# A change to a kernel

A Trainium2 kernel in raw Bass. Each change is traced through the code before it is run; then its result is given, and at the end why.

## The inputs

From the reference program:

~~~python
D_MODEL = 2048
BATCH = 1
SEQ = 256
DEPTH = 1
N_META = 16
EPS = 1e-6
HG_HEADS = 8
HG_KDIM = 128
HG_VDIM = 128
HG_WIDTH_K = HG_HEADS * HG_KDIM
HG_WIDTH_V = HG_HEADS * HG_VDIM
HG_CHUNK = 64
AT_HEADS = 8
AT_HDIM = 128
AT_WIDTH = AT_HEADS * AT_HDIM
IDX_HEADS = 16
IDX_HDIM = 64
IDX_TOPK_MAX = 256
Q_BLOCK = 128
D_FF = 5632
CONV_W = 3
IN_SIZES = (HG_WIDTH_K, HG_WIDTH_K, HG_WIDTH_V, HG_WIDTH_V,
            AT_WIDTH, AT_WIDTH, AT_WIDTH,
            IDX_HEADS * IDX_HDIM, IDX_HDIM, IDX_HEADS,
            D_MODEL, D_MODEL)
D_IN = sum(IN_SIZES)
kernel_name = "hgrn2_dsa_gated_hybrid_block"
_drawn_inputs = setup_inputs
def setup_inputs(seed: int = 0) -> dict:
    key = jax.random.key(seed)
    ks = jax.random.split(key, 20)
    nrm = jax.random.normal
    f32 = jnp.float32
    def gain(k, shape):
        return 1.0 + 0.02 * nrm(k, shape, f32)
    return {
        "x": nrm(ks[0], (BATCH, SEQ, D_MODEL), f32),
        "meta_tokens": nrm(ks[1], (N_META, D_MODEL), f32),
        "attn_norm_w": gain(ks[2], (DEPTH, D_MODEL)),
        "w_in": nrm(ks[3], (DEPTH, D_MODEL, D_IN), f32) * D_MODEL ** -0.5,
        "hgrn_lb_logits": 0.5 * nrm(ks[4], (DEPTH + 1, HG_WIDTH_K), f32),
        "hgrn_norm_w": gain(ks[5], (DEPTH, HG_VDIM)),
        "idx_k_norm_w": gain(ks[6], (DEPTH, IDX_HDIM)),
        "w_branch_hgrn": nrm(ks[7], (DEPTH, HG_WIDTH_V, D_MODEL), f32) * HG_WIDTH_V ** -0.5,
        "w_branch_dsa": nrm(ks[8], (DEPTH, AT_WIDTH, D_MODEL), f32) * AT_WIDTH ** -0.5,
        "w_out": nrm(ks[9], (DEPTH, D_MODEL, D_MODEL), f32) * D_MODEL ** -0.5,
        "ffn_norm_w": gain(ks[10], (DEPTH, D_MODEL)),
        "w_ffn_gate": nrm(ks[11], (DEPTH, D_MODEL, D_FF), f32) * D_MODEL ** -0.5,
        "w_ffn_up": nrm(ks[12], (DEPTH, D_MODEL, D_FF), f32) * D_MODEL ** -0.5,
        "ffn_conv_w": nrm(ks[13], (DEPTH, CONV_W, D_FF), f32) * CONV_W ** -0.5,
        "ffn_conv_b": 0.01 * nrm(ks[14], (DEPTH, D_FF), f32),
        "w_ffn_down": nrm(ks[15], (DEPTH, D_FF, D_MODEL), f32) * D_FF ** -0.5,
        "final_norm_w": gain(ks[16], (D_MODEL,)),
    }
def setup_inputs(seed=0):
    import zlib
    import numpy as np
    out = dict(_drawn_inputs(seed))
    spreads = {}
    factors = {'attn_norm_w': 2.87,
     'hgrn_lb_logits': 2.773,
     'hgrn_norm_w': 6.902,
     'idx_k_norm_w': 3.861,
     'ffn_norm_w': 3.937,
     'ffn_conv_b': 28.5,
     'final_norm_w': 8.42}
    for name, (base, spread) in spreads.items():
        noise = np.random.default_rng([zlib.crc32(name.encode()), seed]).standard_normal(out[name].shape)
        drawn = base * np.exp(spread * noise) if base else spread * noise
        out[name] = __import__('jax').numpy.asarray(drawn.astype(out[name].dtype))
    for name, factor in factors.items():
        out[name] = (out[name] * factor).astype(out[name].dtype)
    return out
~~~

## The kernel

This version passes the check below. Parts that the changes do not touch are left out, as marked.

~~~python
from contextlib import ExitStack
import concourse.bass as bass
from concourse import mybir
F32 = mybir.dt.float32
F32R = mybir.dt.float32r
ACT = mybir.ActivationFunctionType
ALU = mybir.AluOpType
AX = mybir.AxisListType
ds = bass.ds
P = 128
D = 2048
KT = D // P
META, SEQ = 16, 256
T = META + SEQ
T0 = META - 2
TQ = T - T0
HEADS = 8
FF = 5632
FT = FF // P
FH = FT // 2
CH = 16
NC = T // CH
IDXH = 16
TOPK = 64
EPS = 1e-6
SCALE = float(P) ** -0.5
BIG = 2.0 ** 100
FUTURE = -2.0 ** 126
TAKEN = -2.0 ** 127
U_IQ = 0
U_KI = U_IQ + 8
U_QFI = U_KI + 2
U_GATE = U_QFI + 24
U_ATT = U_GATE + 32
U_G = U_ATT + 24
U_MERGE = U_G + 8
U_OUT = U_MERGE + 16
U_FF = U_OUT + 16
U_DOWN = U_FF + 2 * FH
U_FF2 = U_DOWN + FH
U_DOWN2 = U_FF2 + 2 * FH
U_END = U_DOWN2 + FH
C_HQ, C_HG, C_AQ, C_IQ, C_IK, C_IW, C_GA, C_GB = 0, 3072, 4096, 7168, 8192, 8256, 8272, 10320
V_ATTN, V_FFN, V_LB0, V_LB1, V_HGN, V_IDXK, V_CB = 0, 16, 32, 40, 48, 49, 50
V_A = 94
V_C0, V_C1, V_B = 0, 44, 88
V_C2, V_C = 0, 44
UPDATE_BANKS = (3, 4, 6, 7)
ZB = HEADS * T * 4
class Steps:
    def __init__(self, sem):
        self.sem, self.base, self.per, self.i, self.j = sem, 0, 0, None, 0
    def enter(self, i, per):
        self.base, self.i, self.per, self.j = self.base + self.j, i, per, 0
    def leave(self, times):
        assert self.j == self.per, (self.j, self.per)
        self.base, self.i, self.j = self.base + self.per * times, None, 0
    def value(self):
        return self.base + self.j if self.i is None else self.i * self.per + (self.base + self.j)
    def link(self, eng, ins):
        ins.then_inc(self.sem, 1)
        self.j += 1
        eng.wait_ge(self.sem, self.value())
def hybrid_block(nc, x, meta_tokens, attn_norm_w, w_in, hgrn_lb_logits, hgrn_norm_w, idx_k_norm_w,
# ... lines 65 to 67 left out
    with ctx:
        SLAB = 212832
        ctx.enter_context(nc.sbuf_tensor("slab", [P, SLAB // 4], F32))
        ORIGIN = 16512
        def at(name, offset, shape, dt=F32):
            size = 4
            for n in shape[1:]:
                size *= n
            assert offset + size <= SLAB, (name, offset + size)
            return nc.alloc_sbuf_tensor_at(name, shape, dt, offset=ORIGIN + offset, align_bytes=8)
        raw = [at(f"raw{i}", 16384 * i, [P, KT, 256]) for i in range(2)]
        raw_b = [t[:].rearrange("p (b k) c -> p b k c", b=2) for t in raw]
        raw_d = [t[:].rearrange("p (a g) c -> p a (g c)", a=4) for t in raw]
        w_hi = [at(f"w_hi{i}", 32768 + 8192 * i, [P, KT, P], F32R) for i in range(4)]
        w_lo = [at(f"w_lo{i}", 65536 + 8192 * i, [P, KT, P], F32R) for i in range(4)]
        down_hi, down_lo = ([t[:].rearrange("p (a g) c -> p a (g c)", a=4) for t in w] for w in (w_hi, w_lo))
        UA = 98304
        u_hi = at("u_hi", UA, [P, KT, T], F32R)
        u_lo = at("u_lo", UA + 17408, [P, KT, T], F32R)
        m_hi = at("m_hi", UA, [P, KT, TQ], F32R)
        m_lo = at("m_lo", UA + 17408, [P, KT, TQ], F32R)
        R = [133120 + ZB * j for j in range(9)]
        BIAS = R[8]
        STG = BIAS + 2304
        CON = STG + 4112
        x_tok = [at(f"x_tok{i}", R[0] + 8192 * i, [P, D]) for i in range(3)]
        junk = at("junk", R[0] + 24576, [P, D])
        vec_rows = at("vec_rows", R[7], [P, 3, P])
        z_qf = at("z_qf", R[0], [P, 2 * HEADS, T])
        z_q, z_k = z_qf[:, 0:HEADS, :], z_qf[:, HEADS:2 * HEADS, :]
        z_v = at("z_v", R[2], [P, HEADS, T])
        band = at("band", R[3], [P, HEADS, T])
# ... lines 100 to 125 left out
        p_keys = at("p_keys", R[7] + 3712, [P, 2, SEQ])
        p_meta = at("p_meta", R[7] + 5760, [CH, TQ])
        probs2 = at("probs2", R[7] + 6792, [2, CH])
        stat = at("stat", R[7] + 6880, [P, 12])
        ya_hi = at("ya_hi", R[4], [P, HEADS, TQ], F32R)
        ya_lo = at("ya_lo", R[5], [P, HEADS, TQ], F32R)
        z_g = at("z_g", R[3], [P, HEADS, TQ])
        o_sq = at("o_sq", R[0], [P, HEADS, TQ])
        o_rs = at("o_rs", R[1], [P, HEADS, TQ])
        yh_hi = at("yh_hi", R[0], [P, HEADS, TQ], F32R)
        yh_lo = at("yh_lo", R[1], [P, HEADS, TQ], F32R)
        gates = [at(f"gates{a}", R[6] + 2064 * a, [P, 2, TQ]) for a in range(4)]
        h_res = at("h_res", R[0], [P, KT, TQ])
        x_st = [at(f"x_st{a}", R[3] + 3072 * a, [P, 3, 256]) for a in range(2)]
        h_sq = at("h_sq", R[7], [P, TQ])
        ssq = at("ssq", R[7] + 1032, [P, TQ])
        h_rs = at("h_rs", R[7] + 2064, [P, TQ])
        u_tmp = [at(f"u_tmp{a}", R[5] + 1032 * a, [P, TQ]) for a in range(4)]
        hid_hi = at("hid_hi", R[0] + 16512, [P, FH, SEQ], F32R)
        hid_lo = at("hid_lo", R[0] + 39040, [P, FH, SEQ], F32R)
        conv = [at(f"conv{a}", R[7] + 5184 + 1024 * a, [P, SEQ]) for a in range(2)]
        h_tok = [at(f"h_tok{c}", R[0] + 8256 * c, [P, 2, D // 2]) for c in range(2)]
        fin_row = at("fin_row", UA, [P, D])
        f_scr = [at(f"f_scr{a}", UA + 8192 + 2048 * a, [P, 512]) for a in range(2)]
        f_acc = at("f_acc", R[7] + 7232, [P, 2, 4])
        f_ss = at("f_ss", R[7] + 7264, [P, 2])
        f_rs = at("f_rs", R[7] + 7272, [P, 2])
        bias = at("bias", BIAS, [P, 2, T])
        bias2 = at("bias2", BIAS + 2176, [2, CH])
        ident = at("ident", CON, [P, P])
        ones = at("ones", CON + 512, [P, P])
        onehot = at("onehot", CON + 1024, [P, 31])
        vec_a = at("vec_a", CON + 1152, [P, V_A])
        vec_b = at("vec_b", CON + 1536, [P, V_B])
        vec_c = at("vec_c", CON + 1888, [P, V_C])
        eps = at("eps", CON + 2144, [P, 1])
# ... lines 162 to 167 left out
        ps = [ctx.enter_context(nc.psum_tensor(f"ps{i}", [P, 512], F32)) for i in range(8)]
        gate_spill = nc.dram_tensor("gate_spill", (P, 2 * KT, TQ), F32).ap()
        def sem(name):
            return ctx.enter_context(nc.semaphore(name))
        landed = [sem("landed0"), sem("landed1")]
        hi_ready = sem("hi_ready")
        lo_ready = sem("lo_ready")
# ... lines 175 to 177 left out
        merge_free = sem("merge_free")
        out_free = sem("out_free")
# ... lines 180 to 253 left out
        m_sum = sem("m_sum")
        mh_ready = sem("mh_ready")
        m_ready = sem("m_ready")
        x_st_in = [sem("x_st_in0"), sem("x_st_in1")]
        xt_turned = sem("xt_turned")
        xt_ready = sem("xt_ready")
        ssq_ready = sem("ssq_ready")
        ssq_sum = sem("ssq_sum")
        h_std = sem("h_std")
        u2_ready = sem("u2_ready")
        u2h_ready = sem("u2h_ready")
        u2l_ready = sem("u2l_ready")
        conv_ready = sem("conv_ready")
        silu_ready = sem("silu_ready")
        hid_ready = sem("hid_ready")
        hidh_ready = sem("hidh_ready")
        hidl_ready = sem("hidl_ready")
        rows_done = sem("rows_done")
        fin_in = sem("fin_in")
# ... lines 273 to 291 left out
        N_PANELS = U_END // 2
# ... lines 293 to 295 left out
        def down_at(j, i):
            q = 4 * (j // 2) + i
            return q // FH, q % FH
        def down_bank(half, chunk, u, t):
            return 4 * ((chunk + half + 1) % 2) + 2 * t + u
        def chunk_cols(c, t, u):
            return h_tok[c][:, t, :].rearrange("p (g u c) -> p u g c", u=2, c=P)[:, u, :, :]
        @block.sync
        def _(sp):
# ... lines 305 to 314 left out
            for half in range(2):
                sp.dma_start(vec_rows[V_IDXK:V_IDXK + 1, 0, 64 * half:64 * half + 64],
                             idx_k_norm_w).then_inc(vec_in, 16)
            def load(p, slot, source, guarded=True):
                if guarded:
                    sp.wait_ge(lo_ready, 2 * p - 2)
                sp.dma_start(raw[slot][:], source).then_inc(landed[slot], 16)
            def columns(first, count, source, c0):
                with sp.Fori(0, count // 2) as i:
                    for b in range(2):
                        load(2 * i + (first + b), (first + b) % 2, source[:, :, ds(512 * i + (c0 + 256 * b), 256)])
# ... lines 326 to 328 left out
            p = U_KI // 2
            sp.wait_ge(lo_ready, 2 * p - 2)
            for c, src, n in ((0, C_IK, 64), (64, C_IK, 64), (128, C_IW, 16)):
                sp.dma_start(raw[p % 2][:, :, c:c + n], w_cols[:, :, src:src + n]).then_inc(landed[p % 2], 16)
# ... lines 333 to 414 left out
            def stage(c, slot):
                tok = ds(c * CH, CH)
                pool.tensor_copy(kv_st[slot][:, 0, :, 0:CH], z_k[:, :, tok]).then_inc(staged, 1)
                pool.tensor_copy(kv_st[slot][:, 1, :, 0:CH], z_v[:, :, tok]).then_inc(staged, 1)
                if isinstance(c, int) and c == 0:
                    pool.wait_ge(spilled[0], 16 * 16)
                    pool.wait_ge(spilled[1], 16 * 16)
                pool.tensor_copy(q_st[slot][:], z_q[:, :, tok]).then_inc(staged, 1)
                if isinstance(c, int) and c == 0:
                    pool.wait_ge(band_spread, 64)
                pool.tensor_copy(a_st[slot][:], band[:, :, tok]).then_inc(staged, 1)
# ... lines 426 to 433 left out
            def stage_head(h):
                for n in range(3):
                    pool.tensor_copy(qkv_st[:, n, :], z_att[:, ds(h + 8 * n, 1), :].rearrange("p a t -> p (a t)"))\
                        .then_inc(qkv_staged, 1)
# ... lines 438 to 443 left out
            def gate_pair(n, slot):
                pool.dma_start(gates[slot][:], gate_spill[:, :, :].rearrange("p (g k) t -> p g k t", g=2)
                               [:, :, n, :]).then_inc(gate_in[slot], 16)
# ... lines 447 to 455 left out
            def x_panel(slot, cols):
                pool.dma_start(x_st[slot][:, 1:3, :], x_rows[:, :, cols]).then_inc(x_st_in[slot], 16)
                pool.dma_start(x_st[slot][0:META, 0, :], meta_tokens[:, cols]).then_inc(x_st_in[slot], 16)
            def squares(n, tile, last=False):
                pool.wait_ge(out_free, n + 3)
                src = h_res[:, tile, :].rearrange("p a t -> p (a t)")
                ins = pool.tensor_tensor(h_sq[:], src, src, ALU.mult)
                if last:
                    ins.then_inc(ssq_ready, 1)
                else:
                    steps.link(pool, ins)
                    steps.link(pool, pool.tensor_tensor(ssq[:], ssq[:], h_sq[:], ALU.add))
# ... lines 468 to 484 left out
        def _(pe):
            mm = nc.tensor.matmul
            def products(acc, s, ks, mov_hi, mov_lo, wk=None, first=0, last=KT - 1):
                for k in ks:
                    mm(acc, w_hi[s][:, k, :], mov_hi(k), start=(k == first), stop=False)
                    mm(acc, w_hi[s][:, k, :], mov_lo(k), start=False, stop=False)
                    ins = mm(acc, w_lo[s][:, k, :], mov_hi(k), start=False, stop=(k == last))
                return ins
            def tokens(t0, hi=u_hi, lo=u_lo, end=T):
                return lambda k: hi[:, k, t0:end], lambda k: lo[:, k, t0:end]
            def project(n, s, bank, t0, parts=((0, KT),), between=()):
                pe.wait_ge(lo_ready, n + 1)
                for q, (a, b) in enumerate(parts):
                    ins = products(ps[bank][:, 0:T - t0], s, range(a, b), *tokens(t0))
                    if q == len(parts) - 1:
                        ins.then_inc(projected, 1)
                    if q < len(between):
                        between[q]()
# ... lines 503 to 509 left out
            def first_units(n, ks):
                for k in ks:
                    pe.wait_ge(lo_ready, n + 1)
                    pe.wait_ge(ul_ready, k + 1)
                    ins = products(ps[n][:, 0:TQ], n, (k,), *tokens(T0))
                    if k == KT - 1:
                        ins.then_inc(projected, 1)
# ... lines 517 to 537 left out
            def key_squares():
                pe.wait_ge(key_sq, 1)
                mm(ps[2][:, 0:T], ones[:], k_sq[:], start=True, stop=True).then_inc(key_sum, 1)
# ... lines 541 to 579 left out
            def turn(slot, h0, st, col=0):
                pe.wait_ge(staged, st - 2)
                pe.wait_ge(band_taken, 5)
                for n in range(2):
                    ins = nc.tensor.transpose(ps[2][:, P * (n + col):P * (n + col) + P],
                                              kv_st[slot][:, n, h0:h0 + 4, :].rearrange("p h t -> p (h t)"), ident[:])
                ins.then_inc(turned, 1)
# ... lines 587 to 602 left out
            def half_chunk(i, k):
                c = k // 2
                return 16 * i + k, c % 2, 4 * (k % 2), 32 * i + 4 * (c + 1)
# ... lines 606 to 624 left out
            for h in range(HEADS):
                if h >= 6:
                    pe.wait_ge(o_std, h - 5)
                mm(ps[2 + h % 6][:, 0:TQ], ones[:], o_sq[:, h, :], start=True, stop=True).then_inc(o_sum, 1)
            pe.wait_ge(o_std, HEADS)
            with pe.Fori(0, 2) as i:
                for u in range(4):
# ... lines 632 to 638 left out
                    mm(ps[4][0:2, T:T + CH], qkv_st[:, 0, T0:META], qkv_st[:, 1, 0:CH],
                       start=True, stop=True).then_inc(logits, 1)
                    def turn_p(i=i, u=u):
                        pe.wait_ge(p_ready, 4 * i + (u + 1))
                        pe.wait_ge(v_copied, 8 * i + 2 * (u + 1))
                        for t in range(2):
                            nc.tensor.transpose(ps[7][0:CH, 2 + P * t:2 + P * t + P], probs[:, t, 0:META], ident[:])
                            for m in range(2):
                                nc.tensor.transpose(ps[6][:, SEQ * m + P * t:SEQ * m + P * t + P],
                                                    probs[:, t, META + P * m:META + P * m + P], ident[:])
                        nc.tensor.transpose(ps[7][0:CH, 0:2], probs2[:], ident[0:2, 0:2]).then_inc(p_turned, 1)
                    def values(i=i, u=u):
                        pe.wait_ge(p_copied, 8 * i + 2 * (u + 1))
                        pe.wait_ge(ya_ready, 4 * i + (u + 1))
                        mm(ps[2][:, 0:TQ], v_keys[0:CH, 0, :], p_meta[:], start=True, stop=False)
                        mm(ps[2][:, 2:TQ], v_keys[:, 1, :], p_keys[:, 0, :], start=False, stop=False)
                        mm(ps[2][:, 2:TQ], v_keys[:, 2, :], p_keys[:, 1, :], start=False, stop=True)\
                            .then_inc(pv_done, 1)
# ... lines 657 to 659 left out
            def attention_part(n, u):
                products(ps[2 * (u % 2) + 1][:, 0:TQ], n % 4, range(8, 15), lambda k: ya_hi[:, k - 8, :],
                         lambda k: ya_lo[:, k - 8, :], first=8)
                if n == U_MERGE:
                    pe.wait_ge(ya_ready, 9)
                products(ps[2 * (u % 2) + 1][:, 0:TQ], n % 4, (15,), lambda k: ya_hi[:, k - 8, :],
                         lambda k: ya_lo[:, k - 8, :], first=8)
            def hgrn_part(n, u):
                for k in range(8):
                    if n == U_MERGE:
                        pe.wait_ge(yh_ready, k + 1)
                    ins = products(ps[2 * (u % 2)][:, 0:TQ], n % 4, (k,), lambda k: yh_hi[:, k, :],
                                   lambda k: yh_lo[:, k, :], last=7)
                ins.then_inc(projected, 1)
            pe.wait_ge(z_free, U_MERGE - 32 + 2)
            pe.wait_ge(ya_ready, 8)
            pe.wait_ge(lo_ready, U_MERGE + 1)
            attention_part(U_MERGE, 0)
            pe.wait_ge(lo_ready, U_MERGE + 2)
            attention_part(U_MERGE + 1, 1)
            hgrn_part(U_MERGE, 0)
            hgrn_part(U_MERGE + 1, 1)
            for n in (U_MERGE + 2, U_MERGE + 3):
                pe.wait_ge(lo_ready, n + 1)
                pe.wait_ge(merge_free, n - U_MERGE + 1)
                attention_part(n, n - U_MERGE)
                hgrn_part(n, n - U_MERGE)
            with pe.Fori(0, 3) as i:
                for u in range(4):
                    n = U_MERGE + 4 + u
                    pe.wait_ge(lo_ready, 4 * i + (n + 1))
                    pe.wait_ge(merge_free, 4 * i + (u + 5))
                    attention_part(n, u)
                    hgrn_part(n, u)
            pe.wait_ge(merge_free, 17)
            pe.wait_ge(m_ready, 14)
            with pe.Fori(0, 4) as i:
                for u in range(4):
                    n = U_OUT + u
                    if u % 2 == 0:
                        pe.wait_ge(x_st_in[u // 2], 32 * i + 32)
                    pe.wait_ge(out_free, 4 * i + (u + 1))
                    bank = 4 + u % 2
                    for t in range(2):
                        nc.tensor.transpose(ps[bank][:, META + P * t:META + P * t + P],
                                            x_st[u // 2][:, 1 + t, P * (u % 2):P * (u % 2) + P], ident[:])
                    nc.tensor.transpose(ps[bank][:, 0:META], x_st[u // 2][0:META, 0, P * (u % 2):P * (u % 2) + P],
                                        ident[0:META, 0:META]).then_inc(xt_turned, 1)
                    pe.wait_ge(lo_ready, 4 * i + (n + 1))
                    for k in range(KT):
                        if u == 0 and k >= 14:
                            pe.wait_ge(m_ready, k + 1)
                        ins = products(ps[u % 2][:, 0:TQ], n % 4, (k,), lambda k: m_hi[:, k, :], lambda k: m_lo[:, k, :])
                    ins.then_inc(projected, 1)
            pe.wait_ge(ssq_ready, 1)
            mm(ps[6][:, 0:TQ], ones[:], ssq[:], start=True, stop=False)
            pe.wait_ge(ssq_ready, 2)
            mm(ps[6][:, 0:TQ], ones[:], h_sq[:], start=False, stop=True).then_inc(ssq_sum, 1)
            for half, (u_ff, u_down) in enumerate(((U_FF, U_DOWN), (U_FF2, U_DOWN2))):
                def gate_up(u, ks, half=half, u_ff=u_ff):
                    t0, cols = (0, TQ) if u < 2 else (2, SEQ)
                    ins = products(ps[4 * half + u][:, 0:cols], (u_ff + u) % 4, ks, *tokens(t0, m_hi, m_lo, TQ))
                    if ks[-1] == KT - 1:
                        ins.then_inc(projected, 1)
                if half == 0:
                    pe.wait_ge(out_free, 18)
                    pe.wait_ge(lo_ready, u_ff + 3)
                    for k in range(KT):
                        pe.wait_ge(u2l_ready, k + 1)
                        for u in range(3):
                            gate_up(u, (k,))
                    pe.wait_ge(lo_ready, u_ff + 4)
                    gate_up(3, range(KT))
                else:
                    pe.wait_ge(down_added, 4)
                with pe.Fori(1 - half, FH // 2) as i:
                    for u in range(4):
                        pe.wait_ge(lo_ready, 4 * i + (u_ff + u + 1))
                        pe.wait_ge(ff_taken, 4 * i + (2 * FH * half + u + 1))
                        gate_up(u, range(KT))
                def residual(c, u, t):
                    for g in range(4):
                        mm(ps[down_bank(0, c, u, t)][:, P * g:P * g + P],
                           h_res[:, 8 * c + 2 * g + u, 2 + P * t:2 + P * t + P], ident[:], is_transpose=True,
                           start=(g == 0), stop=False, skip_group_check=True)
# ... lines 745 to 761 left out
                for j in range(tail):
                    pe.wait_ge(lo_ready, u_down + j + 1)
                    if j <= FH // 2:
                        c, f = down_at(j, 3)
# ... lines 766 to 770 left out
                if half == 1:
                    for t in range(2):
                        for j in range(tail, FH):
                            pe.wait_ge(lo_ready, u_down + j + 1)
                            ins = down(j, t)
                            if j >= FH - 2:
                                ins.then_inc(rows_done, 1)
        @block.scalar
        def _(act):
            activation = nc.scalar.activation
            def settle():
                act.wait_ge(consts, 6)
            def round_unit(n, m, landed_at):
                if m > 3:
                    act.wait_ge(projected, n - 3)
                if m % 2 == 0:
                    act.wait_ge(landed[(m // 2) % 2], landed_at)
                activation(w_hi[m % 4][:], raw[(m // 2) % 2][:, :, P * (m % 2):P * (m % 2) + P], ACT.Copy)\
                    .then_inc(hi_ready, 1)
            def ahead(n):
                if n + 3 < U_END:
                    round_unit(n + 3, n + 3, landed_by[(n + 3) // 2])
            def pace(n0, per, times):
                out = []
                for u in range(per):
                    units = [n0 + 3 + u + per * t for t in range(times)]
                    if units[-1] >= U_END:
                        return None
                    at = [landed_by[m // 2] for m in units]
                    grows = {b - a for a, b in zip(at, at[1:])}
                    if len(grows) > 1:
                        return None
                    out.append(grows.pop())
                return out
            def loop(n0, per, times, body, early=0):
                full = times
                while full > 1 and pace(n0 + early, per, full) is None:
                    full -= 1
                if full > 1:
                    grows = pace(n0 + early, per, full)
                    with act.Fori(0, full) as i:
                        for u in range(per):
                            m = n0 + early + u + 3
                            body(i, u, lambda m=m, g=grows[u]: round_unit(per * i + m, m, g * i + landed_by[m // 2]))
                for i in range(full if full > 1 else 0, times):
                    for u in range(per):
                        body(i, u, lambda n=n0 + early + per * i + u: ahead(n))
# ... lines 818 to 846 left out
            def score_unit(i, u, split):
                act.wait_ge(scored, 4 * i + (u + 1))
                act.wait_ge(score_added, 4 * i + (u + 1))
                for t in range(2):
                    activation(relu[u % 2][t][:], ps[2 + 2 * (u % 2) + t][:, 0:T], ACT.Relu).then_inc(relu_done, 1)
                split()
# ... lines 853 to 866 left out
            def decays(i, u):
                for s in (2 * u, 2 * u + 1):
                    act.wait_ge(diff_ready, 16 * i + (s + 1))
                    activation(diff[s % 2][:, :, s:CH], diff[s % 2][:, :, s:CH], ACT.Exp).then_inc(decay_ready, 1)
            def gate_unit(i, u, split):
# ... lines 872 to 888 left out
                act.wait_ge(projected, 8 * i + (U_GATE + u + 1))
                activation(gate_st[b][:], ps[(U_GATE + u) % 2][:, 0:TQ], ACT.Copy).then_inc(gates_free, 1)
                act.wait_ge(gates_free, 8 * i + (u + 3))
                act.dma_start(gate_spill[:, ds(8 * i + u, 1), :].rearrange("p a t -> p (a t)"), gate_st[b][:])\
# ... lines 893 to 897 left out
            def copy_tok(k):
                act.wait_ge(turned, k + 1)
                activation(kv_tok[:].rearrange("p a b -> p (a b)"), ps[2][:, 0:2 * P], ACT.Copy).then_inc(tok_copied, 1)
            def att_unit(i, u, split):
                k = 4 * (u // 3) + u % 3
                if u % 3 == 2:
                    copy_tok(16 * i + k)
                    split()
                    copy_tok(16 * i + (k + 1))
                else:
                    split()
                    copy_tok(16 * i + k)
# ... lines 910 to 924 left out
            def head_unit(i, u, split):
                h1 = 4 * i + (u + 1)
                act.wait_ge(v_turned, h1)
                activation(v_keys[0:CH, 0, :], ps[6][0:CH, 0:P], ACT.Copy).then_inc(v_copied, 1)
                activation(v_keys[:, 1:3, :], ps[6][:, P:3 * P].rearrange("p (a b) -> p a b", a=2), ACT.Copy)\
                    .then_inc(v_copied, 1)
# ... lines 931 to 937 left out
                act.wait_ge(p_turned, h1)
                activation(p_keys[:].rearrange("p a b -> p (a b)"), ps[6][:], ACT.Copy).then_inc(p_copied, 1)
                activation(p_meta[:], ps[7][0:CH, 0:TQ], ACT.Copy).then_inc(p_copied, 1)
                act.wait_ge(pv_done, h1)
                settle()
# ... lines 943 to 946 left out
            for h in range(HEADS + 1):
                if h < HEADS:
                    activation(z_g[:, h, :], z_g[:, h, :], ACT.Silu).then_inc(g_ready, 1)
                if h:
                    act.wait_ge(o_gated, h)
                    activation(yh_hi[:, h - 1, :], z_v[:, h - 1, T0:T], ACT.Copy).then_inc(yh_hi_ready, 1)
            def merge_unit(i, u, split):
                act.wait_ge(gate_in[u], 16 * i + 16)
                activation(gates[u][:], gates[u][:], ACT.Sigmoid).then_inc(gate_sig, 1)
                split()
                act.wait_ge(m_sum, 4 * i + (u + 1))
                settle()
                activation(m_hi[:, ds(4 * i + u, 1), :].rearrange("p a t -> p (a t)"), gates[u][:, 0, :], ACT.Copy)\
                    .then_inc(mh_ready, 1)
            ahead(U_MERGE)
            loop(U_MERGE, 4, 4, merge_unit, early=1)
            def out_unit(i, u, split):
                act.wait_ge(xt_turned, 4 * i + (u + 1))
                settle()
                activation(h_res[:, ds(4 * i + u, 1), :].rearrange("p a t -> p (a t)"), ps[4 + u % 2][:, T0:T],
                           ACT.Copy).then_inc(xt_ready, 1)
                split()
            loop(U_OUT, 4, 4, out_unit, early=1)
            act.wait_ge(ssq_sum, 1)
            activation(h_rs[:], ps[6][:, 0:TQ], ACT.Sqrt, bias=eps[:], scale=1.0 / D).then_inc(h_std, 1)
            for k in range(KT):
                act.wait_ge(u2_ready, k + 1)
                activation(m_hi[:, k, :], u_tmp[k % 4][:], ACT.Copy).then_inc(u2h_ready, 1)
            def squares(c, u, ts=(0, 1)):
                for t in ts:
                    n = 8 + (2 * u + t if c == 0 else 4 + 2 * t + u) + 1
                    act.wait_ge(down_added, n)
                    if n > 10:
                        act.wait_ge(f_sq_ready, n - 10)
                    activation(f_scr[n % 2][:].rearrange("p (g c) -> p g c", c=P), chunk_cols(c, t, u), ACT.Square,
                               accum_out=f_acc[:, t, 2 * c + u:2 * c + u + 1]).then_inc(f_sq_ready, 1)
            for half, (u_ff, u_down) in enumerate(((U_FF, U_DOWN), (U_FF2, U_DOWN2))):
                def ff_unit(i, u, split, half=half):
                    split()
                    if u < 2:
                        act.wait_ge(ff_taken, 4 * i + (2 * FH * half + u + 5))
                        activation(conv[u][:], conv[u][:], ACT.Silu).then_inc(silu_ready, 1)
                    else:
                        a = u - 2
                        act.wait_ge(ff_taken, 4 * i + (2 * FH * half + u + 5))
                        settle()
                        activation(hid_hi[:, ds(2 * i + a, 1), :].rearrange("p a t -> p (a t)"), conv[a][:], ACT.Copy)\
                            .then_inc(hidh_ready, 1)
# ... lines 995 to 1003 left out
            for t in range(2):
                squares(1, 0, (t,))
                squares(1, 1, (t,))
                act.wait_ge(f_sum, t + 1)
                activation(f_rs[:, t:t + 1], f_ss[:, t:t + 1], ACT.Sqrt, bias=eps[:], scale=1.0 / D).then_inc(f_std, 1)
                act.wait_ge(f_weighted, 4)
                act.wait_ge(f_rs_ready, t + 1)
# ... lines 1011 to 1013 left out
        def _(dve):
# ... lines 1015 to 1017 left out
            def rest(n, m):
                dve.wait_ge(hi_ready, n + 1)
                v.tensor_tensor(w_lo[m % 4][:], raw[(m // 2) % 2][:, :, P * (m % 2):P * (m % 2) + P],
                                w_hi[m % 4][:].bitcast(F32), ALU.subtract).then_inc(lo_ready, 1)
            def ahead(n, m):
                if isinstance(n, int) and n + 3 >= U_END:
                    return
                rest(n + 3, m + 3)
            v.memset(rstat[:], 1.0).then_inc(z_free, 2)
            v.memset(lb[:], 0.0).then_inc(ff_taken, 4)
            v.memset(spare[:, 2:3], 0.0).then_inc(merge_free, 2)
            v.memset(spare[:, 3:4], 0.0).then_inc(out_free, 2)
            v.memset(spare[:, 4:5], 0.0).then_inc(band_taken, 1)
            dve.wait_ge(vec_turned, 1)
            for n, (dst, cols) in enumerate(((vec_a, V_A), (vec_b, V_B), (vec_c, V_C))):
                v.tensor_copy(dst[:], ps[5 + n][:, 0:cols]).then_inc(vec_ready, 1)
            dve.wait_ge(x_sum, 3)
            dve.wait_ge(x_std, 1)
# ... lines 1036 to 1042 left out
            v.tensor_tensor(lb[:, 1, :], vec_a[:, V_LB0:V_LB0 + 8], lb[:, 0, :], ALU.subtract)
            v.tensor_tensor(lb[:, 2, :], vec_a[:, V_LB1:V_LB1 + 8], lb[:, 0, :], ALU.subtract).then_inc(lb_diff, 1)
            for k in range(KT):
                if k in (4, 8):
                    rest(k // 4 - 1, k // 4 - 1)
                dve.wait_ge(uh_ready, k + 1)
                v.scalar_tensor_tensor(u_lo[:, k, :], ps[2 + k % 6][:, 0:T], vec_a[:, V_ATTN + k:V_ATTN + k + 1],
                                       u_hi[:, k, :].bitcast(F32), ALU.mult, ALU.subtract).then_inc(ul_ready, 1)
            rest(2, 2)
            dve.wait_ge(lb_exp, 1)
# ... lines 1053 to 1091 left out
            def top_keys(t, rounds):
                for r in range(rounds):
                    link(v.max(top8[:], score[t][:]))
                    link(v.match_replace(score[t][:], top8[:], score[t][:], TAKEN))
# ... lines 1096 to 1122 left out
            def differences(i, u):
                for s in (2 * u, 2 * u + 1):
                    v.tensor_tensor(diff[s % 2][:, :, s:CH], zf(z_b, i)[:, :, s:CH],
                                    zf(z_b, i)[:, :, s:s + 1].to_broadcast([P, 2 * NC, CH - s]), ALU.subtract)\
                        .then_inc(diff_ready, 1)
# ... lines 1128 to 1164 left out
            def advance(k, c, h0, update=True, o_bank=5):
                dve.wait_ge(step_done, k + 1)
                o = v.tensor_copy(z_v[:, h0:h0 + 4, ds(c * CH, CH)],
                                  ps[o_bank][:, 0:4 * CH].rearrange("p (h t) -> p h t", h=4))
                if not update:
                    o.then_inc(state_ready, 1)
                    return
                s = state[:, h0:h0 + 4, :]
                link(v.tensor_tensor(s, s, decay[:, h0:h0 + 4, ds(c, 1)].to_broadcast([P, 4, P]), ALU.mult))
                for j in range(4):
                    ins = v.tensor_tensor(state[:, h0 + j, :], ps[UPDATE_BANKS[j]][:, 0:P], state[:, h0 + j, :], ALU.add)
                ins.then_inc(state_ready, 1)
# ... lines 1177 to 1234 left out
            for h in range(HEADS + 1):
# ... lines 1236 to 1239 left out
                if h:
                    dve.wait_ge(yh_hi_ready, h)
                    v.tensor_tensor(yh_lo[:, h - 1, :], z_v[:, h - 1, T0:T], yh_hi[:, h - 1, :].bitcast(F32),
                                    ALU.subtract).then_inc(yh_ready, 1)
            ahead(U_MERGE, U_MERGE)
            with dve.Fori(0, 4) as i:
                for u in range(4):
# ... lines 1247 to 1251 left out
                    v.tensor_tensor(gates[u][:, 1, :], ps[bank + 1][:, 0:TQ], gates[u][:, 1, :], ALU.mult)\
                        .then_inc(merge_free, 1)
                    dve.wait_ge(merge_free, 4 * i + (u + 3))
                    v.tensor_tensor(gates[u][:, 0, :], gates[u][:, 0, :], gates[u][:, 1, :], ALU.add)\
                        .then_inc(m_sum, 1)
# ... lines 1257 to 1259 left out
                    v.tensor_tensor(m_lo[:, t, :].rearrange("p a t -> p (a t)"), gates[u][:, 0, :],
                                    m_hi[:, t, :].rearrange("p a t -> p (a t)").bitcast(F32), ALU.subtract)\
                        .then_inc(m_ready, 1)
            with dve.Fori(0, 4) as i:
                for u in range(4):
                    m = U_OUT + u
                    dve.wait_ge(projected, 4 * i + (m + 1))
                    dve.wait_ge(xt_ready, 4 * i + (u + 1))
                    h = h_res[:, ds(4 * i + u, 1), :].rearrange("p a t -> p (a t)")
                    v.tensor_tensor(h, ps[u % 2][:, 0:TQ], h, ALU.add).then_inc(out_free, 1)
                    ahead(4 * i + (m + 1), m + 1)
            dve.wait_ge(h_std, 1)
            dve.wait_ge(out_free, 18)
            link(v.reciprocal(h_rs[:], h_rs[:]))
            for k in range(KT + 2):
                if k >= 4 and k < KT:
                    dve.wait_ge(u2l_ready, k - 3)
                if k < KT:
                    v.scalar_tensor_tensor(u_tmp[k % 4][:], h_res[:, k, :], vec_a[:, V_FFN + k:V_FFN + k + 1], h_rs[:],
                                           ALU.mult, ALU.mult).then_inc(u2_ready, 1)
                if k >= 2:
                    dve.wait_ge(u2h_ready, k - 1)
                    v.tensor_tensor(m_lo[:, k - 2, :], u_tmp[(k - 2) % 4][:], m_hi[:, k - 2, :].bitcast(F32),
                                    ALU.subtract).then_inc(u2l_ready, 1)
            for half, (u_ff, u_down) in enumerate(((U_FF, U_DOWN), (U_FF2, U_DOWN2))):
                if half == 1:
                    ahead(u_ff, u_ff)
                with dve.Fori(0, FH // 2) as i:
                    steps.enter(i, 4)
                    def low(a):
                        dve.wait_ge(hidh_ready, 2 * i + (FH * half + a + 1))
                        j = ds(2 * i + a, 1)
                        v.tensor_tensor(hid_lo[:, j, :].rearrange("p a t -> p (a t)"), conv[a][:],
                                        hid_hi[:, j, :].rearrange("p a t -> p (a t)").bitcast(F32), ALU.subtract)\
                            .then_inc(hidl_ready, 1)
                    for u in range(4):
                        m = u_ff + u
                        if u == 3:
                            low(0)
                        dve.wait_ge(projected, 4 * i + (m + 1))
                        if u < 2:
                            tap = lambda vec, c: vec[:, ds(2 * i + (c + FH * half + u), 1)]
                            c = conv[u][:]
                            bank = ps[4 * half + u]
                            link(v.tensor_scalar(c, bank[:, 2:TQ], tap(vec_c, V_C2), tap(vec_a, V_CB),
                                                 ALU.mult, ALU.add))
                            link(v.scalar_tensor_tensor(c, bank[:, 1:TQ - 1], tap(vec_b, V_C1), c, ALU.mult, ALU.add))
                            v.scalar_tensor_tensor(c, bank[:, 0:TQ - 2], tap(vec_b, V_C0), c, ALU.mult, ALU.add)\
                                .then_inc(ff_taken, 1)
                        else:
                            c = conv[u - 2][:]
                            dve.wait_ge(silu_ready, 2 * i + (FH * half + u - 1))
                            v.tensor_tensor(c, ps[4 * half + u][:, 0:SEQ], c, ALU.mult).then_inc(ff_taken, 1)
                        ahead(4 * i + (m + 1), m + 1)
                    low(1)
                steps.leave(FH // 2)
                def add(c, u, t, half=half):
                    h = chunk_cols(c, t, u)
                    bank = ps[down_bank(half, c, u, t)][:].rearrange("p (g c) -> p g c", c=P)
                    if half == 0:
                        v.tensor_copy(h, bank).then_inc(down_added, 1)
                    else:
                        v.tensor_tensor(h, bank, h, ALU.add).then_inc(down_added, 1)
                for j in range(1, FH - 3):
                    ahead(u_down + j, u_down + j)
# ... lines 1325 to 1340 left out
            for t in range(2):
# ... lines 1342 to 1344 left out
                dve.wait_ge(f_sq_ready, 4 + 2 * t + 2)
                v.tensor_reduce(f_ss[:, t:t + 1], f_acc[:, t, :], AX.X, ALU.add).then_inc(f_sum, 1)
                dve.wait_ge(f_std, t + 1)
                v.reciprocal(f_rs[:, t:t + 1], f_rs[:, t:t + 1]).then_inc(f_rs_ready, 1)
# ... lines 1349 to 1352 left out
_INS = ['x', 'meta_tokens', 'attn_norm_w', 'w_in', 'hgrn_lb_logits', 'hgrn_norm_w', 'idx_k_norm_w',
        'w_branch_hgrn', 'w_branch_dsa', 'w_out', 'ffn_norm_w', 'w_ffn_gate', 'w_ffn_up',
        'ffn_conv_w', 'ffn_conv_b', 'w_ffn_down', 'final_norm_w']
def kernel(**inputs):
# ... lines 1357 to 1361 left out
    for name in _INS:
        a = np.ascontiguousarray(inputs[name])
        arrays[f"in_{name}_dram"] = a
        args.append(nc.dram_tensor(f"in_{name}_dram", a.shape, mybir.dt.from_np(a.dtype), kind="ExternalInput").ap())
    args.append(nc.dram_tensor("out_0_dram", (1, SEQ, D), F32, kind="ExternalOutput").ap())
# ... lines 1367 to 1370 left out
~~~

## The check

Each version is built for the chip and then run in the instruction-level simulator with its race detector on. The run must end, and the outputs must be finite and agree with the reference within bounds. A version can fail by a data race, a semaphore race, a deadlock, NaN or inf, wrong values, a read of memory that it has not written, or a refusal by the build. The simulator fills memory that was never written with NaN and refuses most reads of bytes that still belong to an earlier tile. The race detector takes semaphore waits and drains, with what follows from them, as order. Queue order serves between TensorE's matmuls and transposes, except in the row-tile case below; on another engine it does not order a compute instruction's write after an earlier compute instruction's read, whatever the distance. It also counts as data races, when nothing orders them, two engines on one PSUM bank and 32-partition quadrant, reads included; two matmuls from different row tiles of one tiling mode into one bank and quadrant; and two Pool instructions in which different Q7 cores both read or both write the same 16 partitions, the cores being counted from each operand's start partition. A wait on an engine's compute instruction covers its earlier compute instructions. Most reads of SBUF or PSUM bytes last written under another tensor's name are refused, padding included.

## Change 1, to the kernel above

~~~diff
--- before.py
+++ after.py
@@ -84,9 +84,11 @@
         UA = 98304
         u_hi = at("u_hi", UA, [P, KT, T], F32R)
         u_lo = at("u_lo", UA + 17408, [P, KT, T], F32R)
-        m_hi = at("m_hi", UA, [P, KT, TQ], F32R)
-        m_lo = at("m_lo", UA + 17408, [P, KT, TQ], F32R)
+        u2_hi = at("u2_hi", UA, [P, KT, TQ], F32R)
+        u2_lo = at("u2_lo", UA + 17408, [P, KT, TQ], F32R)
         R = [133120 + ZB * j for j in range(9)]
+        m_hi = at("m_hi", R[0], [P, KT, TQ], F32R)
+        m_lo = at("m_lo", R[0] + 16512, [P, KT, TQ], F32R)
         BIAS = R[8]
         STG = BIAS + 2304
         CON = STG + 4112
@@ -132,19 +134,20 @@
         z_g = at("z_g", R[3], [P, HEADS, TQ])
         o_sq = at("o_sq", R[0], [P, HEADS, TQ])
         o_rs = at("o_rs", R[1], [P, HEADS, TQ])
-        yh_hi = at("yh_hi", R[0], [P, HEADS, TQ], F32R)
-        yh_lo = at("yh_lo", R[1], [P, HEADS, TQ], F32R)
+        yh_hi = at("yh_hi", UA, [P, HEADS, TQ], F32R)
+        yh_lo = at("yh_lo", UA + 8704, [P, HEADS, TQ], F32R)
         gates = [at(f"gates{a}", R[6] + 2064 * a, [P, 2, TQ]) for a in range(4)]
-        h_res = at("h_res", R[0], [P, KT, TQ])
-        x_st = [at(f"x_st{a}", R[3] + 3072 * a, [P, 3, 256]) for a in range(2)]
-        h_sq = at("h_sq", R[7], [P, TQ])
-        ssq = at("ssq", R[7] + 1032, [P, TQ])
-        h_rs = at("h_rs", R[7] + 2064, [P, TQ])
-        u_tmp = [at(f"u_tmp{a}", R[5] + 1032 * a, [P, TQ]) for a in range(4)]
-        hid_hi = at("hid_hi", R[0] + 16512, [P, FH, SEQ], F32R)
-        hid_lo = at("hid_lo", R[0] + 39040, [P, FH, SEQ], F32R)
+        HRES = R[0] + 2 * FH * SEQ * 4
+        h_res = at("h_res", HRES, [P, KT, TQ])
+        x_st = [at(f"x_st{a}", BIAS + 3072 * a, [P, 3, 256]) for a in range(2)]
+        h_sq = at("h_sq", R[7] + 640, [P, TQ])
+        ssq = at("ssq", R[7] + 1672, [P, TQ])
+        h_rs = at("h_rs", R[7] + 2704, [P, TQ])
+        g_raw = [at(f"g_raw{a}", BIAS + 1032 * a, [P, TQ]) for a in range(2)]
+        hid_hi = at("hid_hi", R[0], [P, FH, SEQ], F32R)
+        hid_lo = at("hid_lo", R[0] + FH * SEQ * 4, [P, FH, SEQ], F32R)
         conv = [at(f"conv{a}", R[7] + 5184 + 1024 * a, [P, SEQ]) for a in range(2)]
-        h_tok = [at(f"h_tok{c}", R[0] + 8256 * c, [P, 2, D // 2]) for c in range(2)]
+        h_tok = [at(f"h_tok{c}", HRES + 8256 * c, [P, 2, D // 2]) for c in range(2)]
         fin_row = at("fin_row", UA, [P, D])
         f_scr = [at(f"f_scr{a}", UA + 8192 + 2048 * a, [P, 512]) for a in range(2)]
         f_acc = at("f_acc", R[7] + 7232, [P, 2, 4])
@@ -260,7 +263,6 @@
         ssq_ready = sem("ssq_ready")
         ssq_sum = sem("ssq_sum")
         h_std = sem("h_std")
-        u2_ready = sem("u2_ready")
         u2h_ready = sem("u2h_ready")
         u2l_ready = sem("u2l_ready")
         conv_ready = sem("conv_ready")
@@ -691,7 +693,6 @@
                     pe.wait_ge(merge_free, 4 * i + (u + 5))
                     attention_part(n, u)
                     hgrn_part(n, u)
-            pe.wait_ge(merge_free, 17)
             pe.wait_ge(m_ready, 14)
             with pe.Fori(0, 4) as i:
                 for u in range(4):
@@ -709,27 +710,28 @@
                     for k in range(KT):
                         if u == 0 and k >= 14:
                             pe.wait_ge(m_ready, k + 1)
-                        ins = products(ps[u % 2][:, 0:TQ], n % 4, (k,), lambda k: m_hi[:, k, :], lambda k: m_lo[:, k, :])
+                        ins = products(ps[6 + u % 2][:, 0:TQ], n % 4, (k,), lambda k: m_hi[:, k, :], lambda k: m_lo[:, k, :])
                     ins.then_inc(projected, 1)
-            pe.wait_ge(ssq_ready, 1)
-            mm(ps[6][:, 0:TQ], ones[:], ssq[:], start=True, stop=False)
-            pe.wait_ge(ssq_ready, 2)
-            mm(ps[6][:, 0:TQ], ones[:], h_sq[:], start=False, stop=True).then_inc(ssq_sum, 1)
             for half, (u_ff, u_down) in enumerate(((U_FF, U_DOWN), (U_FF2, U_DOWN2))):
                 def gate_up(u, ks, half=half, u_ff=u_ff):
                     t0, cols = (0, TQ) if u < 2 else (2, SEQ)
-                    ins = products(ps[4 * half + u][:, 0:cols], (u_ff + u) % 4, ks, *tokens(t0, m_hi, m_lo, TQ))
+                    ins = products(ps[4 * half + u][:, 0:cols], (u_ff + u) % 4, ks, *tokens(t0, u2_hi, u2_lo, TQ))
                     if ks[-1] == KT - 1:
                         ins.then_inc(projected, 1)
                 if half == 0:
-                    pe.wait_ge(out_free, 18)
-                    pe.wait_ge(lo_ready, u_ff + 3)
-                    for k in range(KT):
-                        pe.wait_ge(u2l_ready, k + 1)
-                        for u in range(3):
-                            gate_up(u, (k,))
-                    pe.wait_ge(lo_ready, u_ff + 4)
-                    gate_up(3, range(KT))
+                    pe.wait_ge(lo_ready, u_ff + 1)
+                    pe.wait_ge(u2l_ready, 15)
+                    gate_up(0, range(8))
+                    pe.wait_ge(ssq_ready, 1)
+                    mm(ps[4][:, 0:TQ], ones[:], ssq[:], start=True, stop=False)
+                    pe.wait_ge(ssq_ready, 2)
+                    mm(ps[4][:, 0:TQ], ones[:], h_sq[:], start=False, stop=True).then_inc(ssq_sum, 1)
+                    gate_up(0, range(8, 15))
+                    pe.wait_ge(u2l_ready, 16)
+                    gate_up(0, (15,))
+                    for u in range(1, 4):
+                        pe.wait_ge(lo_ready, u_ff + u + 1)
+                        gate_up(u, range(KT))
                 else:
                     pe.wait_ge(down_added, 4)
                 with pe.Fori(1 - half, FH // 2) as i:
@@ -965,13 +967,14 @@
                 settle()
                 activation(h_res[:, ds(4 * i + u, 1), :].rearrange("p a t -> p (a t)"), ps[4 + u % 2][:, T0:T],
                            ACT.Copy).then_inc(xt_ready, 1)
+                act.wait_ge(out_free, 4 * i + (u + 3))
+                activation(u2_hi[:, ds(4 * i + u, 1), :].rearrange("p a t -> p (a t)"),
+                           h_res[:, ds(4 * i + u, 1), :].rearrange("p a t -> p (a t)"), ACT.Copy,
+                           scale=vec_a[:, ds(4 * i + (V_FFN + u), 1)]).then_inc(u2h_ready, 1)
                 split()
             loop(U_OUT, 4, 4, out_unit, early=1)
             act.wait_ge(ssq_sum, 1)
-            activation(h_rs[:], ps[6][:, 0:TQ], ACT.Sqrt, bias=eps[:], scale=1.0 / D).then_inc(h_std, 1)
-            for k in range(KT):
-                act.wait_ge(u2_ready, k + 1)
-                activation(m_hi[:, k, :], u_tmp[k % 4][:], ACT.Copy).then_inc(u2h_ready, 1)
+            activation(h_rs[:], ps[4][:, 0:TQ], ACT.Sqrt, bias=eps[:], scale=1.0 / D).then_inc(h_std, 1)
             def squares(c, u, ts=(0, 1)):
                 for t in ts:
                     n = 8 + (2 * u + t if c == 0 else 4 + 2 * t + u) + 1
@@ -1266,26 +1269,20 @@
                     dve.wait_ge(projected, 4 * i + (m + 1))
                     dve.wait_ge(xt_ready, 4 * i + (u + 1))
                     h = h_res[:, ds(4 * i + u, 1), :].rearrange("p a t -> p (a t)")
-                    v.tensor_tensor(h, ps[u % 2][:, 0:TQ], h, ALU.add).then_inc(out_free, 1)
+                    v.tensor_tensor(h, ps[6 + u % 2][:, 0:TQ], h, ALU.add).then_inc(out_free, 1)
+                    dve.wait_ge(u2h_ready, 4 * i + (u + 1))
+                    v.scalar_tensor_tensor(u2_lo[:, ds(4 * i + u, 1), :].rearrange("p a t -> p (a t)"), h,
+                                           vec_a[:, ds(4 * i + (V_FFN + u), 1)],
+                                           u2_hi[:, ds(4 * i + u, 1), :].rearrange("p a t -> p (a t)").bitcast(F32),
+                                           ALU.mult, ALU.subtract).then_inc(u2l_ready, 1)
                     ahead(4 * i + (m + 1), m + 1)
             dve.wait_ge(h_std, 1)
-            dve.wait_ge(out_free, 18)
             link(v.reciprocal(h_rs[:], h_rs[:]))
-            for k in range(KT + 2):
-                if k >= 4 and k < KT:
-                    dve.wait_ge(u2l_ready, k - 3)
-                if k < KT:
-                    v.scalar_tensor_tensor(u_tmp[k % 4][:], h_res[:, k, :], vec_a[:, V_FFN + k:V_FFN + k + 1], h_rs[:],
-                                           ALU.mult, ALU.mult).then_inc(u2_ready, 1)
-                if k >= 2:
-                    dve.wait_ge(u2h_ready, k - 1)
-                    v.tensor_tensor(m_lo[:, k - 2, :], u_tmp[(k - 2) % 4][:], m_hi[:, k - 2, :].bitcast(F32),
-                                    ALU.subtract).then_inc(u2l_ready, 1)
             for half, (u_ff, u_down) in enumerate(((U_FF, U_DOWN), (U_FF2, U_DOWN2))):
                 if half == 1:
                     ahead(u_ff, u_ff)
                 with dve.Fori(0, FH // 2) as i:
-                    steps.enter(i, 4)
+                    steps.enter(i, 8)
                     def low(a):
                         dve.wait_ge(hidh_ready, 2 * i + (FH * half + a + 1))
                         j = ds(2 * i + a, 1)
@@ -1296,19 +1293,22 @@
                         m = u_ff + u
                         if u == 3:
                             low(0)
+                        if u >= 2:
+                            c = conv[u - 2][:]
+                            dve.wait_ge(silu_ready, 2 * i + (FH * half + u - 1))
+                            link(v.tensor_tensor(c, c, h_rs[:, 2:TQ], ALU.mult))
                         dve.wait_ge(projected, 4 * i + (m + 1))
                         if u < 2:
                             tap = lambda vec, c: vec[:, ds(2 * i + (c + FH * half + u), 1)]
                             c = conv[u][:]
-                            bank = ps[4 * half + u]
-                            link(v.tensor_scalar(c, bank[:, 2:TQ], tap(vec_c, V_C2), tap(vec_a, V_CB),
+                            g = g_raw[u]
+                            link(v.tensor_tensor(g[:], ps[4 * half + u][:, 0:TQ], h_rs[:], ALU.mult))
+                            link(v.tensor_scalar(c, g[:, 2:TQ], tap(vec_c, V_C2), tap(vec_a, V_CB),
                                                  ALU.mult, ALU.add))
-                            link(v.scalar_tensor_tensor(c, bank[:, 1:TQ - 1], tap(vec_b, V_C1), c, ALU.mult, ALU.add))
-                            v.scalar_tensor_tensor(c, bank[:, 0:TQ - 2], tap(vec_b, V_C0), c, ALU.mult, ALU.add)\
+                            link(v.scalar_tensor_tensor(c, g[:, 1:TQ - 1], tap(vec_b, V_C1), c, ALU.mult, ALU.add))
+                            v.scalar_tensor_tensor(c, g[:, 0:TQ - 2], tap(vec_b, V_C0), c, ALU.mult, ALU.add)\
                                 .then_inc(ff_taken, 1)
                         else:
-                            c = conv[u - 2][:]
-                            dve.wait_ge(silu_ready, 2 * i + (FH * half + u - 1))
                             v.tensor_tensor(c, ps[4 * half + u][:, 0:SEQ], c, ALU.mult).then_inc(ff_taken, 1)
                         ahead(4 * i + (m + 1), m + 1)
                     low(1)
~~~

### Trace

1. Hunks, in order.
 - Layout: `u2_hi`/`u2_lo` take the `UA` places. `m_hi`/`m_lo` go to `R[0]` and `R[0]+16512`.
 - `yh_*` go to `UA` and `UA+8704`. `h_res` and `h_tok` go to `HRES`, `x_st` to `BIAS`, `hid_*` to `R[0]`. `h_sq`, `ssq`, `h_rs` shift in `R[7]`. `g_raw` is new, `u_tmp` goes.
 - Semaphore `u2_ready` is removed.
 - PE: `merge_free` 17 is removed. Out products go to banks 6/7, the ssq sum to bank 4. The `out_free` 18 wait is removed and the first FF units are reordered.
 - ACT: `u2_hi` is made in `out_unit`, and the sqrt reads `ps[4]`.
 - DVE: the out add reads banks 6/7, a `u2_lo` op is added, the normalising loop is removed. `steps.enter(i, 8)` comes with products by `h_rs`.

2. Addresses. ZB is 8704, so R0=133120, R2=150528, R3=159232, R4=167936, R5=176640, R6=185344, R7=194048, BIAS=202752, STG=205056, CON=209168. `m_hi` is 133120–149632 and `m_lo` is 149632–166144. `hid_hi` ends at 155648 and `hid_lo` at 178176, which is HRES (133120+45056). `h_res` ends at 194688, exactly where `h_sq` starts (R7+640). `h_rs` ends at R7+3736, below `conv` at R7+5184. `x_st` ends at 208896, below the constants at 209168. None of these simultaneously live buffers overlap.

3. Does `yh_hi` at UA overwrite `u_hi` still in use? The `yh_hi` write follows `act.wait_ge(o_gated, h)`, and gating needs `z_g`, the evacuated U_G units. Those are the last readers of `u_*`. The evacuation lines are left out, but a `z_g` value requires its projection. PE's merge start reads only `ya` before `yh_ready`. The sizes 8256 and 8704 leave `yh_hi` and `yh_lo` apart.

4. Does `m_hi`/`m_lo` at R0–R3 hit live `o_rs`, `z_v` or `z_g`? `m_lo` tile 0 covers 149632–150664, which reaches `z_v`. ACT writes `m_hi` after `act.wait_ge(m_sum, ...)`, which covers all earlier DVE reads of `o_rs`, `z_g` and `z_v`. The DVE write of `m_lo` needs the `m_hi` value behind `mh_ready`; its exact wait is in lines 1257–1259, left out and unchanged. ACT increments `mh_ready` only after `m_sum`, so the DVE's own `yh_lo` reads of `z_v` are complete. ACT's reads precede `yh_hi_ready`, which DVE waited for.

5. Does `h_res` over `ya_lo` and `gates` race? Tile 0 (178176) lies in `ya_lo`. ACT writes it after `xt_turned` 1, posted by a PE transpose behind every merge matmul, and matmuls complete in order per the Trainium skill's page on TensorE. `gates[2]` starts at 189472, in tile 10, and `gates[3]` follows. Their last DVE reads post `m_ready` 15 and 16. PE takes `m_ready` 16 in unit 0 at k=15, before `xt_turned` 2, so tile 10 (`xt_turned` 11) is safe. Tiles 6–10 over `gates[0..1]` are covered by `m_ready` 14 and then 16.

6. `x_st` at BIAS: the DMA lies over `bias` and the staging at STG. `x_panel` is called in lines left out. The old place overlapped `z_g` at R3, whose reads come after the head phase that uses `bias`. No printed line shows a later reader of BIAS or STG, so no fault appears. Reuse of slots goes by an unchanged wait.

7. Bank 6/7 reuse in the out phase. The last earlier readers are ACT's `p_keys` and `p_meta` copies, used by `values` before `ya_ready` 9, which PE waited for. Unit q waits `out_free` q+1. The base is 2, and unit r ends at r+3, so q-2 is done. For q=0, 2 and 15 the thresholds are 1, 3 and 16. Transposes stay in 4/5 and products in 6/7, so no bank is shared.

8. Removed `merge_free` 17: it guarded bank 0 against merge unit 14. Banks 0–3 are next written by `gate_up`, after `u2l_ready` 15. By then PE itself has taken `m_ready` 16, and DVE's merge reads are past. Closed.

9. The out handshake. For q=0: PE posts `xt_turned` 1, ACT copies `h_res` (`xt_ready` 1), DVE adds (`out_free` 3), and ACT's `act.wait_ge(out_free, 4 * i + (u + 3))` passes at 3. `u2h_ready` 1 follows, then DVE's `u2_lo`. For q=6 the value is 9 and for q=15 it is 18, both met. DVE's read of `h` after its own add is a same-engine hazard; the `u2h_ready` wait covers it through ACT's `out_free` wait.

10. Can it deadlock with weight rounding? ACT's `split` in unit q rounds U_OUT+q+4 after `out_free` q+3, needing only PE unit q. That unit's weights were prepared at q-4 or before the loop. DVE's `ahead` then waits for that rounding after its `u2_lo` op, while ACT depends on nothing later. At q=15 `rest(U_FF+3)` gives `lo_ready` U_FF+4, enough for PE's four first units.

11. `u2_hi` over `yh_hi`: ACT's first write follows `xt_turned` 1 and so all merge reads. The Copy takes a `[P,1]` scale, which the Trainium skill's page on ScalarE allows as a pointer operand. Bias stays default. The hi/lo pair is h·w rounded and its remainder, the form already used for `u_lo`.

12. Start of FF. `u2l_ready` 15 precedes k 0..14 and 16 precedes k=15. The sum goes to bank 4: its last reader is ACT's copy for unit 14, and `xt_ready` 15 is inside `u2l_ready` 15. `ps[0]` stays an open group while bank 4 is used; different banks keep separate written bits. `ssq_ready` comes from Pool, which needs `out_free` up to 18, with no dependence on PE's FF work. Bank 4 is next written after `ff_taken`, hence after DVE took `h_std`.

13. The removed `out_free` 18 waits: on DVE it ordered reads of `h_res` by the deleted loop. On PE, `u2l_ready` 16 includes the last add, so later writes of banks 5–7 are ordered.

14. Step count: u=0 has three links (`g`, tensor_scalar, one STT), u=1 three, u=2 and u=3 one each. The total is 8, matching `enter(i, 8)` and the assertion in `leave`.

15. FF hazards. `g_raw[0]` covers `x_st[0]`, whose PE reads precede `projected` U_FF+1. `g` is written fully before its shifted reads, each behind a link. In the next trip it is rewritten after the links at u=2/3 covered the last read. `conv` at u=2: ACT's Silu posts `silu_ready`, DVE multiplies in place behind a link, then multiplies by PSUM. At u=3 `low(0)` waits `hidh_ready`, which follows ACT's read. The next write of `conv[0]` comes after `low(1)`'s wait and a `g` link. Trips 0, 5 and 10 behave alike.

16. Arithmetic: the token scale commutes with the contraction over channels. The gate is scaled before taps and bias, and up is scaled through `h_rs[:, 2:TQ]`, 256 columns. One PSUM input per DVE operation is kept. `hid_*` over `m_*` is written after FF projections, so PE is past `m_*`.

17. Weighing: no fault is found in the printed lines. The riskiest access is `h_res` over `gates[2..3]`, closed by `pe.wait_ge(m_ready, k + 1)` in unit 0. The residual risk is the unseen first `x_panel` wait against BIAS/STG. A pass is forecast.

Verdict before the run: it passes the check (chance of passing: 83 in 100).

### Result

The version passed the check. It also gave the right result on a Trainium2 chip.

## Why change 1 passed

A near version failed with a data race:

~~~text
PsumBankConflict: PSUM bank conflict (core 0): PE WRITE(ps5) and the earlier Activation READ(ps5) both use PSUM bank 5, partitions 0-31, and nothing orders them: the earlier instruction is Activation instruction #522 and engine PE is only synchronized with Activation instructions through #520.
Prior Instruction I-7308 : ACT Activation out=[dt.float32@h_res_125_set:R[Activation_tmp_7306][[4128, 128], [1, 258]]] in=[dt.float32@ps5_set+14:[[512, 128], [1, 258]], 0, 1, 0] func=ActivationFunctionType.Copy  update:S[xt_ready]++1
[cut]
~~~

From that version to this one:

~~~diff
--- before.py
+++ after.py
@@ -724,7 +724,7 @@
                     gate_up(0, range(8))
                     pe.wait_ge(ssq_ready, 1)
-                    mm(ps[5][:, 0:TQ], ones[:], ssq[:], start=True, stop=False)
+                    mm(ps[4][:, 0:TQ], ones[:], ssq[:], start=True, stop=False)
                     pe.wait_ge(ssq_ready, 2)
-                    mm(ps[5][:, 0:TQ], ones[:], h_sq[:], start=False, stop=True).then_inc(ssq_sum, 1)
+                    mm(ps[4][:, 0:TQ], ones[:], h_sq[:], start=False, stop=True).then_inc(ssq_sum, 1)
                     gate_up(0, range(8, 15))
                     pe.wait_ge(u2l_ready, 16)
@@ -975,5 +975,5 @@
             loop(U_OUT, 4, 4, out_unit, early=1)
             act.wait_ge(ssq_sum, 1)
-            activation(h_rs[:], ps[5][:, 0:TQ], ACT.Sqrt, bias=eps[:], scale=1.0 / D).then_inc(h_std, 1)
+            activation(h_rs[:], ps[4][:, 0:TQ], ACT.Sqrt, bias=eps[:], scale=1.0 / D).then_inc(h_std, 1)
             def squares(c, u, ts=(0, 1)):
                 for t in ts:
~~~

The riskiest place is the sum of squares, which now runs in the middle of `gate_up(0, ...)`. The bank it writes must have no unordered reader.

`out_unit` reads `ps[4 + u % 2]`: unit 14 reads bank 4 and unit 15 reads bank 5. Before the sum, PE executes `pe.wait_ge(u2l_ready, 15)`. Value 15 is posted by DVE after unit 14's add, which followed `dve.wait_ge(xt_ready, 4 * i + (u + 1))` at 15. So unit 14's copy from bank 4 is complete when `mm(ps[4][:, 0:TQ], ones[:], ssq[:], ...)` writes.

The near version wrote `ps[5]` there. A wait that covers unit 15's copy must include `xt_ready` 16, as `u2l_ready` 16 does, and PE takes that value later. `ssq_ready` 1 did not supply the order. The message says the same: an Activation Copy from ps5 updating `xt_ready` is #522, while PE is synchronized only through #520. The message prints a register index, so it does not name the unit, but the waits leave only unit 15: the earlier `out_unit` copies from bank 5, up to unit 13, are inside `u2l_ready` 15.

The rule is in the message (one bank and partitions, two engines, nothing ordering them). The Trainium skill's page on PSUM says such simultaneous access raises a collision error on trn2. The near version on a chip: not run.

The trace in hindsight. The forecast was right. Step 12 decided it: "`xt_ready` 15 is inside `u2l_ready` 15" is the chain that makes bank 4 safe, and the near version's failure on bank 5 confirms that the margin is one unit. Recounted: `HRES` 178176, `h_res` end 194688, `x_st` end 208896, eight links, `out_free` 18 at unit 15. Step 6 rested on left-out lines for the first `x_panel` wait; steps 3, 4 and 12 also leaned on unprinted gating, `mh_ready` and `ssq_ready` lines. The simulator pass settles those doubts for the checker, and the chip run gave right values.

To carry over. When a PSUM matmul is moved ahead of a loop's final wait, check which unit last read the chosen bank and that the semaphore value already waited for covers that unit; with alternating banks, one bank may be covered and the other not.
